# A change to a kernel

A Trainium2 kernel in raw Bass. Each change is traced through the code before it is run; then its result is given, and at the end why.

## The inputs

From the reference program:

~~~python
D_MODEL = 1024
BATCH = 1
SEQ = 256
DEPTH = 2
MLA_HEADS = 8
MLA_NOPE = 64
MLA_ROPE = 32
MLA_V = 64
Q_LORA = 384
KV_LORA = 256
ROPE_BASE = 10000.0
DSA_HEADS = 8
DSA_DIM = 64
IDX_HEADS = 8
IDX_DIM = 32
TOPK_MAX = 256
D_MIX = MLA_HEADS * MLA_V + DSA_HEADS * DSA_DIM
N_EXPERTS = 16
N_GROUPS = 4
EXPERTS_PER_GROUP = N_EXPERTS // N_GROUPS
TOP_K_EXPERTS = 2
GROUP_SCORE_K = 2
D_FF_EXPERT = 512
ALPHA = (2.0 * DEPTH) ** 0.25
BETA = (8.0 * DEPTH) ** -0.25
Q_BLOCK = 128
LN_EPS = 1e-5
RMS_EPS = 1e-6
SPLIT_SIZES = (Q_LORA, KV_LORA, MLA_ROPE, DSA_HEADS * DSA_DIM, DSA_DIM, DSA_DIM,
               IDX_HEADS * IDX_DIM, IDX_DIM, IDX_HEADS)
SPLIT_POINTS = tuple(int(v) for v in np.cumsum(SPLIT_SIZES)[:-1])
IN_COLS = int(sum(SPLIT_SIZES))
DSA_V_START = int(sum(SPLIT_SIZES[:5]))
N_A_LAYERS = DEPTH // 2
N_B_LAYERS = DEPTH - N_A_LAYERS
HG_HEADS = 8
HG_DIM = D_MODEL // HG_HEADS
HG_CHUNK = 32
SW_Q_HEADS = 16
SW_KV_HEADS = 4
SW_WINDOW = 128
REL_BUCKETS = 32
def setup_inputs(seed=0):
    out = dict(first_inputs(seed))
    for name, value in second_inputs(seed + 1).items():
        if name != "x":
            out[name + "_2"] = value
    return out
def setup_inputs(seed=0):
    import zlib
    import numpy as np
    out = dict(_drawn_inputs(seed))
    spreads = {}
    factors = {'q_norm_g': 8.0,
     'kv_norm_g': 8.0,
     'router_bias': 3.987,
     'hgrn_lb_logits_2': 4.801,
     'hgrn_gnorm_w_2': 30.892,
     'swa_sinks_2': 24.175,
     'rel_bias_2': 4.093,
     'ffn_conv_b_2': 8.0}
    for name, (base, spread) in spreads.items():
        noise = np.random.default_rng([zlib.crc32(name.encode()), seed]).standard_normal(out[name].shape)
        drawn = base * np.exp(spread * noise) if base else spread * noise
        out[name] = __import__('jax').numpy.asarray(drawn.astype(out[name].dtype))
    for name, factor in factors.items():
        out[name] = (out[name] * factor).astype(out[name].dtype)
    return out
~~~

## The kernel

This version passes the check below. Parts that the changes do not touch are left out, as marked.

~~~python
from contextlib import ExitStack
import numpy as np
import concourse.bass as bass
from concourse import mybir
from concourse.alu_op_type import AluOpType as ALU
F32 = mybir.dt.float32
F32R = mybir.dt.float32r
I32 = mybir.dt.int32
U32 = mybir.dt.uint32
ACT = mybir.ActivationFunctionType
AX = mybir.AxisListType
P = 128
T = 256
NT = T // P
D = 1024
KD = D // P
DEPTH = 2
# ... lines 18 to 23 left out
QK = NOPE + ROPE
# ... lines 25 to 57 left out
DOWN = GC // 2
IN_UNIT = [0, 10]
# ... lines 60 to 65 left out
        self.place, self.before, self.step, self.turns = place, before, 0, 1
# ... lines 67 to 88 left out
def const_arrays():
# ... lines 90 to 94 left out
    ident = np.eye(P, dtype=np.float32)
    before = np.triu(np.ones((P, P), np.float32), 1)
# ... lines 97 to 266 left out
def build(nc, io, out):
    W, J, freed, order = plan()
    with ExitStack() as ctx:
# ... lines 270 to 272 left out
        def sem(name):
            if name not in sems:
                sems[name] = ctx.enter_context(nc.semaphore(name))
            return sems[name]
# ... lines 277 to 279 left out
        bank = [ctx.enter_context(nc.psum_tensor(f"bank{b}", [P, 512], F32)) for b in range(8)]
# ... lines 281 to 283 left out
        x_high = sb("x_high", [P, KD, T], F32R)
        x_low = sb("x_low", [P, KD, T], F32R)
        w_high = [sb(f"w_high{c}", [P, 2, KD, P], F32R) for c in range(2)]
        w_low = [sb(f"w_low{c}", [P, 2, KD, P], F32R) for c in range(2)]
        x_tok = sb("x_tok", [P, NT, D])
        res = sb("res", [P, NT, D])
        with ExitStack() as routed:
            onehot, tok_high = (routed.enter_context(nc.sbuf_tensor(*n, F32R)) for n in (("onehot", [P, NT, E * CAP]), ("tok_high", [P, NT, D])))
        with ExitStack() as feed:
            g_high, g_low = ([feed.enter_context(nc.sbuf_tensor(f"{n}{c}", [P, 2, T], F32R)) for c in range(2)] for n in ("g_high", "g_low"))
        xT = sb("xT", [P, KD, T])
        ln_gb = sb("ln_gb", [P, 2, D])
        ident = sb("ident", [P, P])
# ... lines 297 to 299 left out
        causal, negdist, before = tables[:, 0:NK], tables[:, NK:2 * NK], tables[:, 2 * NK:2 * NK + P]
# ... lines 301 to 393 left out
        def loaded(eng, name, i=None):
            u = W[name]
            v = 16 * (u.before + 1)
            eng.wait_ge(slot_full[u.place], v if i is None else v + i * (16 * u.step))
            return u
        def reuse(pe, name, i=None):
            u = J[name]
            if u.before > 0:
                pe.wait_ge(bank_free[u.place], at(u, i))
            return bank[u.place]
        def done(ins, name):
            ins.then_inc(bank_full[J[name].place], 1)
        def produced(eng, name, i=None):
            eng.wait_ge(bank_full[J[name].place], at(J[name], i, 1))
            return bank[J[name].place]
        def drained(ins, name):
            ins.then_inc(bank_free[J[name].place], 1)
        def evacuated(eng, name, i=None):
            eng.wait_ge(bank_free[J[name].place], at(J[name], i, 1))
        class Chain:
            def __init__(self, eng, name):
                self.eng, self.sem, self.n, self.base = eng, sem(name), 0, None
            def __call__(self, ins):
                self.n += 1
                ins.then_inc(self.sem, 1)
                self.eng.wait_ge(self.sem, self.n if self.base is None else self.base + self.n)
# ... lines 420 to 492 left out
        def _(sp):
            last, begun = {}, set()
            sp.dma_start(ident[:, :], io["c_ident"]).then_inc(sem("ident_in"), 16)
            for t in range(NT):
                sp.dma_start(x_tok[:, t, :], io["x"][0, P * t:P * (t + 1), :]).then_inc(sem(f"x_in{t}"), 16)
            def stream(name, i=None):
# ... lines 499 to 517 left out
                if name[1] == "f2":
                    for a, b, o, landed in ((C_KR, C_KR + ROPE, 0, sem("kr_in")), (C_IK, IN_COLS, ROPE, slot_full[u.place])):
                        sp.dma_start(slot(u, KD, N_KI)[:, :, o:o + b - a], rows_of(name, io["w_in"][name[0], :, a:b], KD)).then_inc(landed, 16)
# ... lines 521 to 523 left out
            def overflow(l, body):
# ... lines 525 to 534 left out
                for i, n in enumerate(("ln2_g", "ln2_b")):
                    sp.dma_start(ln_gb[:, i, :], io[n][l].unsqueeze(0).to_broadcast([P, D])).then_inc(sem("ln2_rows"), 16)
# ... lines 537 to 554 left out
        def _(pool):
# ... lines 556 to 563 left out
            def norm_rows(k, g, b):
                if k:
                    pool.wait_ge(sem("ln_done"), 2 * k)
                pool.dma_start(ln_gb[:, 0, :], g.unsqueeze(0).to_broadcast([P, D])).then_inc(sem("ln_rows"), 16)
                pool.dma_start(ln_gb[:, 1, :], b.unsqueeze(0).to_broadcast([P, D])).then_inc(sem("ln_rows"), 16)
# ... lines 569 to 571 left out
            pool.dma_start(rbias[:, :], io["router_bias"].unsqueeze(0).to_broadcast([P, E])).then_inc(sem("router_in"), 16)
# ... lines 573 to 589 left out
            pool.dma_start(gnorm[:, :], io["hgrn_gnorm_w_2"].to_broadcast([P, P])).then_inc(sem("gnorm_in"), 16)
            pool.dma_start(sinks[:, 0, :], io["swa_sinks_2"].to_broadcast([P, SWQ])).then_inc(sem("sinks_in"), 16)
# ... lines 592 to 607 left out
            for li, m in enumerate(LEVELS):
                for s in range(2):
# ... lines 610 to 612 left out
                    chain(nc.gpsimd.tensor_tensor(Sd[:, :, 0, :], Sd[:, :, 0, :], Pd[:, :, 1, m - 1:m].to_broadcast([P, nb, m]), ALU.mult))
                    nc.gpsimd.tensor_tensor(Pd[:, :, 1, :], Pd[:, :, 1, :], Pd[:, :, 0, m - 1:m].to_broadcast([P, nb, m]), ALU.mult)\
                        .then_inc(sem("decays"), 1)
            evacuated(pool, (2, "rb"))
            pool.dma_start(skew.rearrange("p (h n) -> h p n", h=SWQ), bias_rows.unsqueeze(1).to_broadcast([SWQ, P, NK])).then_inc(sem("skew_out"), 16)
# ... lines 618 to 627 left out
            nc.gpsimd.tensor_tensor(F["bias"], F["bias"], F["band"].unsqueeze(1).to_broadcast([P, SWQ, NK]), ALU.add).then_inc(sem("bias_ready"), 1)
# ... lines 629 to 633 left out
        def _(act):
            link = Chain(act, "act_chain")
            act.dma_start(rep[:, :, :], io["c_rep"]).then_inc(sem("rep_in"), 16)
            for l in range(DEPTH):
                act.dma_start(gain_rows[5 * l:5 * l + 3, :], io["q_norm_g"][l].rearrange("(a p) -> a p", p=P)).then_inc(sem("gains_in"), 16)
                act.dma_start(gain_rows[5 * l + 3:5 * l + 5, :], io["kv_norm_g"][l].rearrange("(a p) -> a p", p=P)).then_inc(sem("gains_in"), 16)
            def copy(dst, src):
                return nc.scalar.activation(dst, src, ACT.Copy)
            def split_slot(l, name, n):
# ... lines 643 to 664 stand in the diff
                def half(t, g):
                    b = produced(act, (l, f"yxT{t}{g}"))
                    drained(copy(xT[:, 4 * g:4 * g + 4, P * t:P * (t + 1)], b[:, :].rearrange("p (c n) -> p c n", c=4)), (l, f"yxT{t}{g}"))
                std_of(2 * l, 0)
                half(0, 0)
                half(0, 1)
                std_of(2 * l, 1)
# ... lines 672 to 676 left out
            def split_out(l, j):
# ... lines 678 to 681 left out
                copy(ring_half(w_high, j), out_half(l, j)).then_inc(sem("high_ready"), 1)
            def softmax_heads(l, heads, probs, probsT, outT, sink=False):
                for p in range(heads // 2 + 4):
                    if 0 <= p - 4:
                        b = produced(act, (l, f"O{p - 4}"))
                        if l < DEPTH:
# ... lines 688 to 690 left out
                    for k in (2 * p, 2 * p + 1) if p < heads // 2 else ():
# ... lines 692 to 694 left out
                        for t in range(NT):
                            w = probs[:, k % 6, K0[t]:K0[t] + KEYS[t]]
                            last = nc.scalar.activation(w, w, ACT.Exp, bias=negmax[:, k, t:t + 1], scale=-1.0, accum_out=rowsum[:, k, t:t + 1])
# ... lines 698 to 704 stand in the diff
                drained(copy(A["ikdk"][:, 1, :], b[:, T:2 * T]), (l, "ikdk"))
                if l == 0:
                    act.dma_start(causal, io["c_causal"]).then_inc(sem("masks_in"), 16)
# ... lines 708 to 710 left out
                def squares(name, parts):
                    b = produced(act, (l, name))
                    for i, (dst, sq, g) in enumerate(parts):
# ... lines 714 to 719 left out
                _, last = squares("c", [(A["kvaT"][:, 1, :], 4, 4)])
                drained(last, (l, "c"))
                split_slot(l, "a", IN_UNIT[l] + 2)
                b = produced(act, (l, "iq"))
                drained(copy(A["iqT"], b[:, :].rearrange("p (c n) -> p c n", c=2)), (l, "iq"))
                split_slot(l, "b", IN_UNIT[l] + 3)
# ... lines 726 to 733 left out
                _, last = squares("a", [(A["qaT"][:, 0, :], 0, 0), (A["qaT"][:, 1, :], 1, 1)])
# ... lines 735 to 740 left out
                split_slot(l, "d", IN_UNIT[l] + 4)
                _, last = squares("b", [(A["qaT"][:, 2, :], 2, 2), (A["kvaT"][:, 0, :], 3, 3)])
                drained(last, (l, "b"))
                split_slot(l, "e", IN_UNIT[l] + 5)
# ... lines 745 to 747 left out
                for i, n in enumerate("de"):
# ... lines 749 to 752 left out
                for t in range(NT):
                    for h in range(2):
                        b = produced(act, (l, f"q{t}{h}"))
                        from_, to = (x.rearrange("p (j n) -> p j n", n=2 * QK) for x in (b[:, 0:384], A["q_tok"][:, t, 384 * h:384 * (h + 1)]))
                        copy(to[:, :, 0:QK], from_[:, :, 0:QK])
                        copy(to[:, :, QK:QK + ROPE], from_[:, :, QK + NOPE:2 * QK])
                        drained(copy(to[:, :, QK + ROPE:2 * QK], from_[:, :, QK:QK + NOPE]), (l, f"q{t}{h}"))
# ... lines 760 to 822 left out
            transposed_split(None, 0, "in", whole=True)
            for l in range(DEPTH):
                mixer(l)
                norm_and_transposed(l)
                experts(l)
# ... lines 828 to 833 stand in the diff
                def split_rows(n):
                    u = loaded(act, (2, rows_name(n)))
                    for ab in range(2):
                        half = slice(SLOT // 2 * ab, SLOT // 2 * (ab + 1))
                        copy(flat(w_high[n % 2])[:, half], slots[u.place][:, half]).then_inc(sem("high_ready"), 1)
# ... lines 839 to 882 left out
            def split_ffn(l, j, i, c):
                for ab, n in enumerate("ab"):
                    raw = slot(loaded(act, (l, f"F{n}{j}"), i), KD, 256)
                    copy(w_high[c][:, ab, :, :], raw[:, :, P * c:P * (c + 1)]).then_inc(sem("high_ready"), 1)
            def split_down(l, i):
# ... lines 888 to 890 left out
                for k in range(2):
                    half = slice(SLOT // 2 * k, SLOT // 2 * (k + 1))
                    copy(flat(w_high[i % 2])[:, half], slots[u.place][:, half]).then_inc(sem("high_ready"), 1)
# ... lines 894 to 934 left out
            transposed_split(5, 2, "z", whole=True)
# ... lines 936 to 956 left out
            for t in range(NT):
                std_of(7, t)
        @block.vector
        def _(dve):
            link = Chain(dve, "dve_chain")
# ... lines 962 to 972 stand in the diff
                            ins = V.scalar_tensor_tensor(res[:, t, cols], x_tok[:, t, cols], ALPHA, b[:, :], ALU.mult, ALU.add)
                            drained(ins, (l, f"{y}{t}{h}"))
                            evacuated(dve, (l, f"{y}{t}{h}"))
                        last = V.bn_stats(ln_stats[:, t, h, :], res[:, t, cols])
                    link(last)
                    V.bn_aggr(ln_mv[:, t, :], ln_stats[:, t, :, :].rearrange("p a b -> p (a b)")).then_inc(sem("ln_moments"), 1)
                    dve.wait_ge(sem("ln_moments"), 2 * k + t + 1)
                    if k in (1, 3):
                        dve.wait_ge(sem("ln2_rows"), 32 * (k // 2 + 1))
                    else:
                        dve.wait_ge(sem("ln_rows"), 32 * ([0, 2, 4, 5, 6, 7].index(k) + 1))
                    link(V.scalar_tensor_tensor(res[:, t, :], res[:, t, :], ln_mv[:, t, 0:1], ln_gb[:, 0, :], ALU.subtract, ALU.mult))
                    dve.wait_ge(sem("ln_root"), 2 * k + t + 1)
                    link(V.reciprocal(ln_std[:, t:t + 1], ln_std[:, t:t + 1]))
                    for h, ready in enumerate(("ln_half", "ln_done")):
                        cols = slice(512 * h, 512 * (h + 1))
                        V.scalar_tensor_tensor(x_tok[:, t, cols], res[:, t, cols], ln_std[:, t:t + 1], ln_gb[:, 1, cols], ALU.mult, ALU.add)\
                            .then_inc(sem(ready), 1)
# ... lines 991 to 1006 left out
            def copy_probs(l, p, probsT):
                for k in (2 * p, 2 * p + 1):
                    b = produced(dve, (l, f"T{k}"))
# ... lines 1010 to 1017 stand in the diff
                    drained(V.tensor_tensor(x_low[x], b[:, :].rearrange("p (c n) -> p c n", c=4), x_high[x].bitcast(F32), ALU.subtract), (l, f"{y}xT{t}{g}"))
            def low_slot(l, name, n, parts=range(2)):
                raw = slot(W[(l, name)], KD, 256)
                for ab in parts:
# ... lines 1022 to 1029 stand in the diff
                dve.wait_ge(sem("high_ready"), 2 * OUT_UNIT[l] + j + 1)
                V.tensor_tensor(ring_half(w_low, j), out_half(l, j), ring_half(w_high, j).bitcast(F32), ALU.subtract).then_inc(sem("split"), 1)
            def low_mix(l, j):
                b = produced(dve, (l, f"O{j}"))
                dve.wait_ge(sem("mix_high"), HEADS * l + j + 1)
# ... lines 1035 to 1042 stand in the diff
                    dve.wait_ge(sem("masks_in"), 64)
                evacuated(dve, (l, "dviw"))
                for h in range(IDX_HEADS):
# ... lines 1046 to 1060 left out
                low_slot(l, "d", IN_UNIT[l] + 4)
                for _ in range(2):
                    pick()
                low_slot(l, "e", IN_UNIT[l] + 5)
                for _ in range(2):
# ... lines 1066 to 1068 left out
                V.tensor_tensor(A["qaT"], A["qaT"], A["rstd"][:, 0:1, :].to_broadcast([P, 3, T]), ALU.mult).then_inc(sem("latents"), 1)
                V.tensor_tensor(A["kvaT"], A["kvaT"], A["rstd"][:, 1:2, :].to_broadcast([P, 2, T]), ALU.mult).then_inc(sem("latents"), 1)
                half = ROPE // 2
                cos, sin = rope_cs[:, :, 0:half], rope_cs[:, :, half:ROPE]
                kr, first, second = A["krt"], A["rt"][:, 0:2, :], A["rt"][:, 2:4, :]
                V.tensor_tensor(first[:, :, 0:half], kr[:, :, 0:half], cos, ALU.mult)
                V.tensor_tensor(first[:, :, half:ROPE], kr[:, :, 0:half], sin, ALU.mult)
                V.tensor_tensor(second[:, :, 0:half], kr[:, :, half:ROPE], sin, ALU.mult)
                link(V.tensor_tensor(second[:, :, half:ROPE], kr[:, :, half:ROPE], cos, ALU.mult))
                for o in (ROPE, NOPE):
                    V.tensor_tensor(A["kr_tok"][:, :, o:o + half], first[:, :, 0:half], second[:, :, 0:half], ALU.subtract)
                    last = V.tensor_tensor(A["kr_tok"][:, :, o + half:o + ROPE], first[:, :, half:ROPE], second[:, :, half:ROPE], ALU.add)
                last.then_inc(sem("kr_roped"), 1)
                dve.wait_ge(sem("kr_roped"), l + 1)
                for _ in range(4, TOPK // 8):
# ... lines 1084 to 1112 left out
                drained(V.tensor_copy(kT[ROPE:NOPE, :, 1, :], b[ROPE:NOPE, 0:T].unsqueeze(1).to_broadcast([ROPE, HEADS // 2, T])), (l, "krT"))
# ... lines 1114 to 1134 left out
            def route(l):
# ... lines 1136 to 1169 left out
                V.tensor_tensor(gates[:, :, :], gates[:, :, :], wsum[:, :].unsqueeze(2).to_broadcast([P, NT, E]), ALU.mult).then_inc(sem("gates_ready"), 1)
# ... lines 1171 to 1226 left out
                                last = V.tensor_tensor(B["S"][:, t, 0:P].rearrange("p (e s) -> p e s", e=2),
                                                       rank[:, t, two].unsqueeze(2).to_broadcast([P, 2, CAP]),
                                                       pos[:, :].unsqueeze(1).to_broadcast([P, 2, CAP]), ALU.is_equal)
# ... lines 1230 to 1247 left out
                    V.tensor_copy(most[:, 3:4], most[:, 0:1]).then_inc(over(l, "done"), 1)
# ... lines 1249 to 1254 left out
            def recurrent():
# ... lines 1256 to 1264 left out
                V.tensor_tensor(lb[:, 0:2, :], lb[:, 0:2, :], lb[:, 2:3, :].to_broadcast([P, 2, 8]), ALU.subtract).then_inc(sem("lb_shifted"), 1)
# ... lines 1266 to 1272 left out
                def low_rows(n):
                    u = W[(2, rows_name(n))]
                    for ab in range(2):
                        half = slice(SLOT // 2 * ab, SLOT // 2 * (ab + 1))
                        dve.wait_ge(sem("high_ready"), 2 * (HG_UNIT + 8 + n) + ab + 1)
                        V.tensor_tensor(flat(w_low[n % 2])[:, half], slots[u.place][:, half], flat(w_high[n % 2])[:, half].bitcast(F32), ALU.subtract)\
                            .then_inc(sem("split"), 1)
# ... lines 1280 to 1301 left out
                def weigh_gates(h):
# ... lines 1303 to 1306 left out
                    link(V.tensor_tensor(g, g, gnorm[:, :].unsqueeze(1).unsqueeze(1).to_broadcast([P, NT, 4, P]), ALU.mult))
                for li, m in enumerate(LEVELS + [P]):
# ... lines 1309 to 1330 left out
                for t in range(NT):
# ... lines 1332 to 1335 left out
                    for s in range(2):
                        evacuated(dve, (2, f"R{t}{s}"))
                        o = C["O"][:, t, 512 * s:512 * (s + 1)].rearrange("p (h n) -> p h n", n=HG_DIM)
                        V.tensor_tensor(o, o, sums_of(t)[:, 4 * s:4 * s + 4].unsqueeze(2).to_broadcast([P, 4, P]), ALU.mult).then_inc(sem("recur_out"), 1)
                dve.wait_ge(sem("recur_out"), 4)
            def split_ffn(l, j, i, c):
                before_ = 2 * (FFN_UNIT[l] + c + (2 * STEPS - 2 if i is None else 2 * j)) + (0 if i is None else 8 * i)
                for ab, n in enumerate("ab"):
                    raw = slot(W[(l, f"F{n}{j}")], KD, 256)
                    dve.wait_ge(sem("high_ready"), before_ + (ab + 1))
                    V.tensor_tensor(w_low[c][:, ab, :, :], raw[:, :, P * c:P * (c + 1)], w_high[c][:, ab, :, :].bitcast(F32), ALU.subtract)\
                        .then_inc(sem("split"), 1)
            def low_down(l, i):
                raw = slots[W[(l, f"Fw{i}")].place]
                for k in range(2):
                    half = slice(SLOT // 2 * k, SLOT // 2 * (k + 1))
                    dve.wait_ge(sem("high_ready"), 2 * (FFN_UNIT[l] + 2 * STEPS + i) + k + 1)
                    V.tensor_tensor(flat(w_low[i % 2])[:, half], raw[:, half], flat(w_high[i % 2])[:, half].bitcast(F32), ALU.subtract).then_inc(sem("split"), 1)
# ... lines 1354 to 1360 stand in the diff
                    base = (l - 2) * STEPS + (STEPS - 1 if i is None else j)
                    more = 0 if i is None else 2 * i
                    w = F["cws"][:, j % 2, :].rearrange("p (k a c) -> p k a c", k=4, a=2)
                    if i is None:
# ... lines 1365 to 1388 left out
                    for c in range(2):
# ... lines 1390 to 1393 left out
                        if i is None:
# ... lines 1395 to 1404 left out
                step(2, None, None)
                for i in range(2, DOWN):
                    low_down(l, i)
# ... lines 1408 to 1414 stand in the diff
            dve.wait_ge(sem("sinks_in"), 16)
            link(V.tensor_scalar(sinks[:, 1, :], sinks[:, 0, :], -1.0, None, ALU.mult))
            low_tokens(2, "z", 4)
# ... lines 1418 to 1420 left out
            for p in range(SWQ // 2 + 2):
                for k in (2 * p, 2 * p + 1) if p < SWQ // 2 else ():
                    softmax_scores(3, k, G["prob"], SWD ** -0.5, G["bias"][:, k, :], sink=True)
                if 1 <= p <= SWQ // 2:
                    reciprocals(3, p - 1, sink=True)
                if p >= 2:
# ... lines 1427 to 1433 stand in the diff
        def _(pe):
            mm = nc.tensor.matmul
            def product(dst, lhs, rhs, n):
                for c in range(n):
                    last = mm(dst, lhs(c), rhs(c), start=(c == 0), stop=(c == n - 1))
                return last
            def tok(t):
                return slice(P * t, P * (t + 1))
# ... lines 1442 to 1454 stand in the diff
                for p in range(n // 2 + 3):
                    if p < n // 2:
                        bs = [reuse(pe, (l, f"S{2 * p + i}")) for i in range(2)]
                        for t in range(NT):
                            for i in range(2):
                                last = score(2 * p + i, t, bs[i][:, K0[t]:K0[t] + KEYS[t]])
                                if t == NT - 1:
                                    done(last, (l, f"S{2 * p + i}"))
                    if p >= 3:
# ... lines 1464 to 1467 left out
                        for c, t in enumerate((0, 0, 1)):
# ... lines 1469 to 1473 left out
                    if 0 <= p - 2 < n // 2:
                        j = p - 2
                        pe.wait_ge(sem("probs_ready"), pairs_before[l] + j + 1)
                        for k in (2 * j, 2 * j + 1):
                            b = reuse(pe, (l, f"T{k}"))
                            for c in range(3):
                                last = nc.tensor.transpose(b[:, tok(c)], probs[:, k % 6, tok(c)], ident[:, :])
                            done(last, (l, f"T{k}"))
            def project_out(l, y, mixT, names):
# ... lines 1483 to 1490 stand in the diff
            def split_out(l):
                bs = [[reuse(pe, (l, f"y{t}{h}")) for h in range(2)] for t in range(NT)]
                def block(j, t, h):
                    c, dst = slice(512 * h, 512 * (h + 1)), bs[t][h][:, :]
                    high, low = (ring_half(w, j)[:, c] for w in (w_high, w_low))
                    mm(dst, x_high[:, j, tok(t)], high, start=(j == 0), stop=False)
                    mm(dst, x_high[:, j, tok(t)], low, start=False, stop=False)
                    last = mm(dst, x_low[:, j, tok(t)], high, start=False, stop=(j == KD - 1))
                    if j == KD - 1:
                        done(last, (l, f"y{t}{h}"))
                    return last
                def ready(j):
                    evacuated(pe, (l, f"O{j}"))
                    pe.wait_ge(sem("split"), 2 * OUT_UNIT[l] + j + 1)
                for j in range(4):
                    ready(j)
# ... lines 1507 to 1510 left out
                for j, h in ((4, 0), (5, 0), (6, 0), (4, 1), (5, 1), (7, 0), (6, 1), (7, 1)):
                    if h == 0:
                        ready(j)
# ... lines 1514 to 1517 left out
            def split_product(dst, high, low):
                for k in range(KD):
                    mm(dst, high[:, k, :], x_high[:, k, :], start=(k == 0), stop=False)
                    mm(dst, high[:, k, :], x_low[:, k, :], start=False, stop=False)
                    last = mm(dst, low[:, k, :], x_high[:, k, :], start=False, stop=(k == KD - 1))
                return last
            def passes(dst, n, ab, kinds, t=None, first=False, last=False):
                x = slice(0, T) if t is None else tok(t)
                d = dst[:, T * ab:T * (ab + 1)] if t is None else dst[:, T * ab + P * t:T * ab + P * (t + 1)]
                for k in range(KD):
                    for kind in kinds:
                        weight = (w_low if kind == "w" else w_high)[n % 2][:, ab, k, :]
                        ins = mm(d, weight, (x_low if kind == "x" else x_high)[:, k, x], start=(first and k == 0 and kind == "h"),
                                 stop=(last and k == KD - 1 and kind == kinds[-1]))
                return ins
            def transposes_out(l, y):
                for t in range(NT):
                    for g in range(2):
                        evacuated(pe, (l, f"{y}xT{t}{g}"))
            def narrow(l, t):
                pe.wait_ge(sem("x_whole"), 4 * l + 2 * t + 2)
                if t == 0:
                    s2 = slot(loaded(pe, (l, "f2")), KD, N_KI)
                    pe.wait_ge(sem("kr_in"), 16 * (l + 1))
                    b = reuse(pe, (l, "ikdk"))
                else:
                    s2, b = slot(W[(l, "f2")], KD, N_KI), bank[J[(l, "ikdk")].place]
                product(b[0:N_KI, tok(t)], lambda c: s2[:, c, :], lambda c: xT[:, c, tok(t)], KD)
                return b
            def pair(l, name, n):
                b = reuse(pe, (l, name))
                for i in range(2):
                    pe.wait_ge(sem("split"), 2 * n + i + 1)
                    last = split_product(b[:, T * i:T * (i + 1)], w_high[n % 2][:, i, :, :], w_low[n % 2][:, i, :, :])
# ... lines 1552 to 1560 stand in the diff
                pair(l, "iq", IN_UNIT[l] + 1)
                b = reuse(pe, (l, "dviw"))
                evacuated(pe, (l, "ikdk"))
                for t in range(NT):
                    nc.tensor.transpose(b[:, tok(t)], A["ikdk"][:, 1, tok(t)], ident[:, :])
                for t in range(NT):
                    o = T + N_KI * t
                    last = nc.tensor.transpose(b[:, o:o + N_KI], A["ikdk"][0:N_KI, 0, tok(t)], ident[0:N_KI, 0:N_KI])
# ... lines 1569 to 1573 left out
                mm(b[:, 0:T], rep[IK, 0, :], A["ikdk"][IK, 0, :], start=True, stop=True)
                done(mm(b[:, T:2 * T], rep[0:HD, 1, :], A["ikdk"][0:HD, 1, :], start=True, stop=True), (l, "rep"))
                pair(l, "a", IN_UNIT[l] + 2)
# ... lines 1577 to 1584 left out
                pair(l, "b", IN_UNIT[l] + 3)
# ... lines 1586 to 1590 left out
                pair(l, "d", IN_UNIT[l] + 4)
                pair(l, "e", IN_UNIT[l] + 5)
# ... lines 1593 to 1600 left out
                for t in range(NT):
                    last = nc.tensor.transpose(b[0:QK, tok(t)], A["kr_tok"][:, t, :], ident[:, :])
# ... lines 1603 to 1684 left out
            def experts(l):
                def tokens(j, n):
                    b = reuse(pe, (l, f"G{j}{n}"))
                    for i in range(2):
                        parts = [(x, t) for t in range(NT) for x in (tok_high, tok_low)]
# ... lines 1690 to 1693 left out
                def first_tokens():
                    bs = [reuse(pe, (l, f"G0{n}")) for n in range(4)]
                    busy(bs[0], 2)
                    def parts(n, i, some):
# ... lines 1698 to 1721 left out
                def pair(p):
# ... lines 1723 to 1726 left out
                    bs = [reuse(pe, (l, f"Hg{p}")), reuse(pe, (l, f"Hu{p}"))]
# ... lines 1728 to 1762 left out
                    bs = [reuse(pe, (l, f"Y{h}{p}")) for h in range(2)]
# ... lines 1764 to 1824 left out
            def recurrent():
# ... lines 1826 to 1833 left out
                pe.wait_ge(sem("x_high_ready"), 4 * DEPTH + 4)
                for ab in range(2):
                    pe.wait_ge(sem("high_ready"), 2 * n + ab + 1)
                    passes(b, n, ab, "h", first=True)
                    pe.wait_ge(sem("split"), 2 * n + ab + 1)
# ... lines 1839 to 1846 left out
                for li in range(len(LEVELS) + 1):
# ... lines 1848 to 1865 left out
                    high, low = (flat(w[li % 2]).rearrange("p (c n) -> p c n", c=4) for w in (w_high, w_low))
                    for c in range(4):
                        if c % 2 == 0:
                            pe.wait_ge(sem("split"), 2 * (HG_UNIT + 8 + li) + c // 2 + 1)
                        for t in range(NT):
                            dst, k = bank[J[names[t]].place][:, :], 4 * g + c
                            mm(dst, x_high[:, k, tok(t)], high[:, c, :], start=(k == 0), stop=False)
                            mm(dst, x_low[:, k, tok(t)], high[:, c, :], start=False, stop=False)
                            last = mm(dst, x_high[:, k, tok(t)], low[:, c, :], start=False, stop=(k == KD - 1))
                            if k == KD - 1:
# ... lines 1876 to 1897 left out
                def transposed(t):
                    for i in (2 * t, 2 * t + 1):
                        pe.wait_ge(sem("recur_out"), i + 1)
                        b = reuse(pe, (2, f"hoT{i}"))
                        for c in range(4):
                            last = nc.tensor.transpose(b[:, tok(c)], C["O"][:, t, tok(4 * (i % 2) + c)], ident[:, :])
                        done(last, (2, f"hoT{i}"))
                us = [loaded(pe, (2, f"ho{i}")) for i in range(4)]
                transposed(0)
                for t in range(NT):
# ... lines 1908 to 1915 stand in the diff
                        if t == 0 and h == 0:
# ... lines 1917 to 1949 stand in the diff
                        before_ = 2 * (FFN_UNIT[l] + c + (2 * STEPS - 2 if i is None else 2 * j)) + (0 if i is None else 8 * i)
                        b = reuse(pe, (l, f"U{j}{c}"), i)
                        for ab in range(2):
                            pe.wait_ge(sem("split"), before_ + (ab + 1))
                            last = split_product(b[:, T * ab:T * (ab + 1)], w_high[c][:, ab, :, :], w_low[c][:, ab, :, :])
# ... lines 1955 to 1960 left out
                bs = [[reuse(pe, (l, f"z{t}{h}")) for h in range(2)] for t in range(NT)]
                def unit(i, tiles, halves=range(2)):
                    gh, gl = g_high[i % 2], g_low[i % 2]
                    high, low = (flat(w[i % 2]).rearrange("p (k n) -> p k n", k=2) for w in (w_high, w_low))
                    pe.wait_ge(sem("g_low"), (l - 2) * DOWN + i + 1)
                    for k in range(2):
                        first, final = i == 0 and k == 0, i == DOWN - 1 and k == 1
                        pe.wait_ge(sem("split"), 2 * (FFN_UNIT[l] + 2 * STEPS + i) + k + 1)
                        for t in tiles:
                            for h in halves:
                                mm(bs[t][h][:, :], gh[:, k, tok(t)], high[:, k, 512 * h:512 * (h + 1)], start=first, stop=False)
                            for h in halves:
                                mm(bs[t][h][:, :], gh[:, k, tok(t)], low[:, k, 512 * h:512 * (h + 1)], start=False, stop=False)
                            for h in halves:
                                last = mm(bs[t][h][:, :], gl[:, k, tok(t)], high[:, k, 512 * h:512 * (h + 1)], start=False, stop=final)
# ... lines 1976 to 1991 left out
            def values(t):
# ... lines 1993 to 1996 left out
                pe.wait_ge(sem("x_whole"), 4 * DEPTH + 2 * t + 2)
                return product(b[:, T * t:T * (t + 1)], lambda c: xT[:, c, tok(t)], lambda c: slot(u, KD, 256)[:, c, :], KD)
            transpose_tile(2, "z", 0, normed(5))
# ... lines 2000 to 2040 left out
~~~

## The check

Each version is built for the chip and then run in the instruction-level simulator with its race detector on. The run must end, and the outputs must be finite and agree with the reference within bounds. A version can fail by a data race, a semaphore race, a deadlock, NaN or inf, wrong values, a read of memory that it has not written, or a refusal by the build. The simulator fills memory that was never written with NaN and refuses most reads of bytes that still belong to an earlier tile.

## Change 1, to the kernel above

~~~diff
--- before.py
+++ after.py
@@ -643,22 +643,25 @@
                 raw = slot(loaded(act, (l, name)), KD, 256)
                 for ab in range(2):
                     copy(w_high[n % 2][:, ab, :, :], raw[:, :, P * ab:P * (ab + 1)]).then_inc(sem("high_ready"), 1)
-            def split_first(l):
-                for i, name in enumerate(("f1", "c")):
+            def split_first(l, parts=range(2)):
+                for i, name in ((i, ("f1", "c")[i]) for i in parts):
                     copy(w_high[0][:, i, :, :], slot(loaded(act, (l, name)), KD, P)).then_inc(sem("high_ready"), 1)
             def std_of(k, t):
                 act.wait_ge(sem("ln_moments"), 2 * k + t + 1)
                 nc.scalar.activation(ln_std[:, t:t + 1], ln_mv[:, t, 1:2], ACT.Sqrt, bias=eps[:, 0:1]).then_inc(sem("ln_root"), 1)
             def transposed_split(k, l, y, whole=False):
-                for t in range(NT):
-                    if k is not None:
-                        std_of(k, t)
-                    for g in range(2 if whole else 0):
-                        b = produced(act, (l, f"{y}xT{t}{g}"))
-                        copy(xT[:, 4 * g:4 * g + 4, P * t:P * (t + 1)], b[:, :].rearrange("p (c n) -> p c n", c=4)).then_inc(sem("x_whole"), 1)
+                def copies(t, to, ready):
                     for g in range(2):
                         b = produced(act, (l, f"{y}xT{t}{g}"))
-                        copy(x_high[:, 4 * g:4 * g + 4, P * t:P * (t + 1)], b[:, :].rearrange("p (c n) -> p c n", c=4)).then_inc(sem("x_high_ready"), 1)
+                        copy(to[:, 4 * g:4 * g + 4, P * t:P * (t + 1)], b[:, :].rearrange("p (c n) -> p c n", c=4)).then_inc(sem(ready), 1)
+                for t in range(NT):
+                    if k is not None and (t == 0 or not whole):
+                        std_of(k, t)
+                    if whole:
+                        copies(t, xT, "x_whole")
+                    if k is not None and whole and t == 0:
+                        std_of(k, 1)
+                    copies(t, x_high, "x_high_ready")
             def high_rows(t):
                 copy(grouped(tok_high, t), spread(x_tok, t)).then_inc(sem("tok_high"), 1)
             def norm_and_transposed(l):
@@ -698,7 +701,7 @@
                         if k % 2:
                             last.then_inc(sem("exp_done"), 1)
             def mixer(l):
-                split_first(l)
+                split_first(l, [1] if l else range(2))
                 split_slot(l, "iq", IN_UNIT[l] + 1)
                 b = produced(act, (l, "ikdk"))
                 copy(A["ikdk"][0:N_KI, 0, :], b[0:N_KI, 0:T])
@@ -828,6 +831,8 @@
                 overflow(l)
                 if l == DEPTH - 1:
                     split_slot(2, "hq0", HG_UNIT)
+                else:
+                    split_first(l + 1, [0])
                 transposed_split(2 * l + 1, l, "m", whole=l < DEPTH - 1)
             def recurrent():
                 names = [f"h{n}{i}" for n in "qf" for i in range(4)]
@@ -962,11 +967,9 @@
             V = nc.vector
             b = produced(dve, (0, "gains"))
             drained(V.tensor_copy(gains[:, :], b[:, 0:10]), (0, "gains"))
-            def norm(k, l, y, from_psum, low_between=None):
+            def norm(k, l, y, from_psum):
                 for t in range(NT):
                     for h in range(2):
-                        if t and h and low_between is not None:
-                            low_tokens(l, y, low_between, [0])
                         cols = slice(512 * h, 512 * (h + 1))
                         if from_psum:
                             b = produced(dve, (l, f"{y}{t}{h}"))
@@ -1010,8 +1013,8 @@
                     if k >= 4:
                         produced(dve, (l, f"O{k // 2 - 2}"))
                     drained(V.tensor_copy(probsT[:, k % 4, :], b[:, 0:NK]), (l, f"T{k}"))
-            def low_tokens(l, y, times_before, tiles=range(NT)):
-                for n, (t, g) in ((2 * t + g, (t, g)) for t in tiles for g in range(2)):
+            def low_tokens(l, y, times_before):
+                for n, (t, g) in enumerate((t, g) for t in range(NT) for g in range(2)):
                     dve.wait_ge(sem("x_high_ready"), 4 * times_before + n + 1)
                     x = (slice(None), slice(4 * g, 4 * g + 4), slice(P * t, P * (t + 1)))
                     b = produced(dve, (l, f"{y}xT{t}{g}"))
@@ -1022,8 +1025,8 @@
                     dve.wait_ge(sem("high_ready"), 2 * n + ab + 1)
                     V.tensor_tensor(w_low[n % 2][:, ab, :, :], raw[:, :, P * ab:P * (ab + 1)], w_high[n % 2][:, ab, :, :].bitcast(F32), ALU.subtract)\
                         .then_inc(sem("split"), 1)
-            def low_first(l):
-                for i, name in enumerate(("f1", "c")):
+            def low_first(l, parts=range(2)):
+                for i, name in ((i, ("f1", "c")[i]) for i in parts):
                     dve.wait_ge(sem("high_ready"), 2 * IN_UNIT[l] + i + 1)
                     V.tensor_tensor(w_low[0][:, i, :, :], slot(W[(l, name)], KD, P), w_high[0][:, i, :, :].bitcast(F32), ALU.subtract).then_inc(sem("split"), 1)
             def low_out(l, j):
@@ -1035,8 +1038,10 @@
                 drained(V.tensor_tensor(x_low[:, j, :], b[:, 0:T], x_high[:, j, :].bitcast(F32), ALU.subtract), (l, f"O{j}"))
             def mixer(l):
                 work, causal_, iw = A["work"], causal, A["iw"]
+                if l:
+                    low_first(l, [0])
                 low_tokens(*((l - 1, "m") if l else (0, "in")), l)
-                low_first(l)
+                low_first(l, [1] if l else range(2))
                 for n, name in enumerate(("iq", "a", "b")):
                     low_slot(l, name, IN_UNIT[l] + 1 + n)
                 if l == 0:
@@ -1354,7 +1359,7 @@
                 dve.wait_ge(sem("g_high"), (l - 2) * DOWN + i + 1)
                 V.tensor_tensor(g_low[i % 2][:, :, :], F["gT"][:, 2 * i:2 * i + 2, :], g_high[i % 2][:, :, :].bitcast(F32), ALU.subtract).then_inc(sem("g_low"), 1)
             def feed_forward(l):
-                low_tokens(l, "y", 2 * (l - DEPTH) + 3, [1])
+                low_tokens(l, "y", 2 * (l - DEPTH) + 3)
                 evacuated(dve, (l, "cw"))
                 cw = F["cw"].rearrange("p k (a n) -> p k a n", a=2)
                 def step(j, i, following):
@@ -1408,7 +1413,7 @@
             recurrent()
             for c in range(2):
                 split_ffn(2, 0, 0, c)
-            norm(4, 2, "y", True, 3)
+            norm(4, 2, "y", True)
             feed_forward(2)
             names = ["kv0"] + [f"sq{i}" for i in range(4)]
             norm(5, 2, "z", True)
@@ -1427,7 +1432,7 @@
                     copy_probs(3, p - 2, G["probT"])
             for c in range(2):
                 split_ffn(3, 0, 0, c)
-            norm(6, 3, "y", True, 5)
+            norm(6, 3, "y", True)
             feed_forward(3)
             norm(7, 3, "z", True)
         @block.tensor
@@ -1442,13 +1447,19 @@
             def busy(b, n):
                 for _ in range(n):
                     mm(b[:, :], ident[:, :], ident[:, :].unsqueeze(1).to_broadcast([P, 4, P]), start=True, stop=True)
+            FILL = {("m", 0): 12, ("y", 1): 7}
             def transpose_tile(l, y, t, ready):
+                if (y, t) in FILL:
+                    busy_half(reuse(pe, (l, f"{y}xT{t}1")), FILL[(y, t)])
                 for g in range(2):
                     ready(t, g)
                     b = reuse(pe, (l, f"{y}xT{t}{g}"))
                     for c in range(4):
                         last = nc.tensor.transpose(b[:, P * c:P * (c + 1)], x_tok[:, t, P * (4 * g + c):P * (4 * g + c + 1)], ident[:, :])
                     done(last, (l, f"{y}xT{t}{g}"))
+            def busy_half(b, n):
+                for _ in range(n):
+                    mm(b[:, 0:T], ident[:, :], ident[:, :].unsqueeze(1).to_broadcast([P, 2, P]), start=True, stop=True)
             def normed(k):
                 return lambda t, g: pe.wait_ge(sem(("ln_half", "ln_done")[g]), 2 * k + t + 1)
             def heads(l, n, score, value, probs, probsT):
@@ -1483,8 +1494,6 @@
                 us = [loaded(pe, (l, n)) for n in names]
                 for t in range(NT):
                     for h in range(2):
-                        if t and h:
-                            transpose_tile(l, y, 0, normed(6))
                         b = reuse(pe, (l, f"{y}{t}{h}"))
                         done(product(b[:, :], lambda c: mixT[:, c, tok(t)],
                                      lambda c: slot(us[c // 2], 2, 1024)[:, c % 2, 512 * h:512 * (h + 1)], KD), (l, f"{y}{t}{h}"))
@@ -1552,9 +1561,15 @@
                 done(last, (l, name))
             def mixer(l):
                 b = narrow(l, 1)
+                pe.wait_ge(sem("split"), 2 * IN_UNIT[l] + 1)
+                pe.wait_ge(sem("x_high_ready"), 4 * (l + 1))
+                for k in range(KD):
+                    mm(b[:, T:2 * T], w_high[0][:, 0, k, :], x_high[:, k, :], start=(k == 0), stop=False)
+                    mm(b[:, T:2 * T], w_low[0][:, 0, k, :], x_high[:, k, :], start=False, stop=False)
                 transposes_out(*((l - 1, "m") if l else (0, "in")))
-                pe.wait_ge(sem("split"), 2 * IN_UNIT[l] + 1)
-                done(split_product(b[:, T:2 * T], w_high[0][:, 0, :, :], w_low[0][:, 0, :, :]), (l, "ikdk"))
+                for k in range(KD):
+                    last = mm(b[:, T:2 * T], w_high[0][:, 0, k, :], x_low[:, k, :], start=False, stop=(k == KD - 1))
+                done(last, (l, "ikdk"))
                 b = reuse(pe, (l, "c"))
                 pe.wait_ge(sem("split"), 2 * IN_UNIT[l] + 2)
                 done(split_product(b[:, 0:T], w_high[0][:, 1, :, :], w_low[0][:, 1, :, :]), (l, "c"))
@@ -1908,8 +1923,6 @@
                     for i in (2 * t, 2 * t + 1):
                         evacuated(pe, (2, f"hoT{i}"))
                     for h in range(2):
-                        if t and h:
-                            transpose_tile(2, "y", 0, normed(4))
                         b = reuse(pe, (2, f"y{t}{h}"))
                         done(product(b[:, :], lambda c: C["mixT"][:, c, tok(t)],
                                      lambda c: slot(us[c // 2], 2, 1024)[:, c % 2, 512 * h:512 * (h + 1)], KD), (2, f"y{t}{h}"))
@@ -1917,33 +1930,28 @@
                             transposed(1)
             def next_x(l, y, k):
                 n, before_x = FFN_UNIT[l], 4 * (2 * (l - DEPTH) + 3)
-                bs = [reuse(pe, (l, "U00"), 0)]
-                pe.wait_ge(sem("x_high_ready"), before_x + 2)
-                for g in range(2):
-                    evacuated(pe, (l, f"{y}xT0{g}"))
-                for ab in range(2):
-                    pe.wait_ge(sem("split"), 2 * n + ab + 1)
-                    passes(bs[0], n, ab, "hwx", 0, first=True, last=True)
-                bs.append(reuse(pe, (l, "U01"), 0))
-                pe.wait_ge(sem("split"), 2 * (n + 1) + 1)
-                passes(bs[1], n + 1, 0, "hwx", 0, first=True, last=True)
-                transpose_tile(l, y, 1, normed(k))
-                pe.wait_ge(sem("split"), 2 * (n + 1) + 2)
-                passes(bs[1], n + 1, 1, "hwx", 0, first=True, last=True)
+                for t in range(NT):
+                    transpose_tile(l, y, t, normed(k))
                 b = reuse(pe, (l, "cw"))
                 pe.wait_ge(sem("cw_in"), 48 * (l - 1))
+                busy_half(b, 1)
                 for i in range(2):
                     last = nc.tensor.transpose(b[:, 88 * i:88 * (i + 1)], (conv_taps if l == DEPTH else F["cw_rows"])[0:88, i, :], ident[0:88, 0:88])
                 done(last, (l, "cw"))
+                b = reuse(pe, (l, "U00"), 0)
                 pe.wait_ge(sem("x_high_ready"), before_x + 4)
-                for c in range(2):
-                    for ab in range(2):
-                        passes(bs[c], n + c, ab, "hw", 1, first=True)
-                        if c == 0 and ab == 0:
-                            for g in range(2):
-                                evacuated(pe, (l, f"{y}xT1{g}"))
-                        last = passes(bs[c], n + c, ab, "x", 1, last=True)
-                    done(last, (l, f"U0{c}"))
+                for ab in range(2):
+                    pe.wait_ge(sem("split"), 2 * n + ab + 1)
+                    passes(b, n, ab, "hw", first=True)
+                    if ab == 0:
+                        transposes_out(l, y)
+                    last = passes(b, n, ab, "x", last=True)
+                done(last, (l, "U00"))
+                b = reuse(pe, (l, "U01"), 0)
+                for ab in range(2):
+                    pe.wait_ge(sem("split"), 2 * (n + 1) + ab + 1)
+                    last = split_product(b[:, T * ab:T * (ab + 1)], w_high[1][:, ab, :, :], w_low[1][:, ab, :, :])
+                done(last, (l, "U01"))
             def feed_forward(l):
                 def step(j, i):
                     for c in range(2):
~~~

### Trace

1. The hunks, in order.
- H1, ScalarE: `split_first` takes `parts`. In `transposed_split` with `whole`, `std_of(k, 1)` moves between tile 0's `xT` copies and its `x_high` copies. Touches `ln_std`, `ln_moments`, `ln_root`.
- H2, H3, ScalarE: for layer 1 the `f1` copy into `w_high[0][:, 0]` moves from `mixer(1)` to before `transposed_split(1, 0, "m")`. Touches `high_ready` and the weight slot.
- H4, H5, H8 to H10, VectorE: `low_between` goes, and `feed_forward` runs `low_tokens` over both tiles.
- H6, H7, VectorE: `low_first(1, [0])` moves ahead of `low_tokens`. Touches `w_low[0][:, 0]` and `split`.
- H11, TensorE: filler matmuls `busy_half` into columns 0:T of bank `{y}xT{t}1` for ("m", 0) and ("y", 1).
- H12, H14, TensorE: the early `transpose_tile(l, "y", 0, ...)` leaves the output projections.
- H13, TensorE: the `ikdk` product splits into `x_high` passes, then `x_low` passes.
- H15, TensorE: `next_x` transposes both tiles, adds a filler in bank `cw`, then computes `U00` and `U01` over all T.

2. H1 applies to k = 1 (l = 0, "m") and k = 5 ("z"). Can the earlier `std_of(k, 1)` block for ever? It needs `ln_moments >= 2k + 2`. VectorE raises that in tile 1 of `norm`, after tile 0's `ln_done`, which needs only `ln_root >= 2k + 1` from `std_of(k, 0)`. For k = 5, tile 1 also needs `produced(z10)` and `produced(z11)`, and TensorE issues `unit` before `transpose_tile(2, "z", 0, normed(5))`. Nothing there needs `x_high_ready`. The two roots write different columns of `ln_std` in the order 0, 1, so `ln_root` counts as before. With k None no root is issued.

3. H2, H3, counts. Layer 1 needs `high_ready` 21 for `f1` and 22 for `c` (`2 * IN_UNIT[1] + i + 1`, IN_UNIT[1] = 10). `transposed_split` does not raise `high_ready`, and `split_first` was the first statement of `mixer`. The `f1` copy is still increment 21 and `c` is 22.

4. H3, write after read on `w_high[0][:, 0]`. The last printed readers in layer 0 are the `split_out` matmuls through `ring_half`. ScalarE passes `norm_and_transposed(0)` first, whose `std_of(0, 1)` needs `ln_moments >= 2`, raised after VectorE's `produced` on all four `y` banks. Those `done` marks sit on the j = 7 blocks, and the Trainium skill, TensorE: Matmul & The Clock Gate, states that matmuls complete in program order. Whether `experts` uses `w_high` lies in lines left out. The printed code already puts `split_slot(2, "hq0", HG_UNIT)` at this same position for the last layer, after the same waits of `experts` and `overflow`. The `loaded(act, (1, "f1"))` wait stays with the copy. What frees that slot is in `stream`, which is left out.

5. H6, H7. `low_first(1, [0])` waits for `high_ready >= 21`, reads the slot and `w_high[0][:, 0]`, and raises `split` to 21. `low_tokens` does not raise `split`, so part 1 is still 22. Increment 21 comes before ScalarE's `std_of(1, 0)`, which VectorE's `norm(1)` needs, so the wait is met on arrival. The write to `w_low[0]` follows VectorE's own `produced` on the `y` banks.

6. H13, data. `x_high_ready >= 4(l + 1)`: the "in" split gives 1 to 4, and layer 0's "m" split gives 5 to 8, so 4 and 8 cover both tiles. This agrees with `low_tokens`, `4 * times_before + n + 1`. The `x_low` reads come after `transposes_out`, which waits on the `drained` marks carried by the `x_low` subtractions. Is there a cycle at l = 0? VectorE now must finish `low_tokens` before `split` reaches 1, and it needs only banks TensorE produced before `narrow(0, 1)`. All three terms, high·high, low·high and high·low, remain.

7. H13, written-bits. `narrow` finishes its `start` groups in columns 0:T first. The Trainium skill, PSUM — Partial Sum Buffer, says `first_mm` clears the bits of the whole bank on the written quadrants but no data. The new group has one `start` at k = 0 and no other matmul comes between its parts, since `transposes_out` holds only waits. The sum accumulates correctly.

8. H11. Shapes: `ident` [128, 128] against a moving operand of 2 × 128 = 256 columns into `b[:, 0:T]`, fp32 into PSUM, within one bank. `reuse` waits on `bank_free` when `u.before > 0`, so the earlier reader has drained. The four transposes then overwrite all 512 columns before `done`. The new point is that the `reuse` of `xT{t}1` precedes the g = 0 transposes. For ("m", 0) the bank's earlier tenant must be freed without `mxT00`. The expert banks are drained in `experts`, and tile 0's `ln_done` needs only `std_of(k, 0)`. Neither needs `mxT00`. For ("y", 1), only `next_x` calls `transpose_tile`, in layers 2 and 3. The bank assignment in `plan()` is left out. `busy_half` is defined before any call runs.

9. H4, H5, H8 to H10, H12, H14. Layer 2: TensorE produces `y00` to `y11`, then transposes tile 0 after `ln_half >= 9` and `ln_done >= 9`, and tile 1 after 10. VectorE's `norm(4)` no longer waits on `x_high_ready`. `low_tokens(2, "y", 3)` waits for 13, 14, 15, 16; layer 3 has times_before 5 and 21 to 24. The removed call carried the waits for n = 0, 1, and the full loop now has them. ScalarE for a split that is not whole runs `std_of(4, 0)`, tile 0 copies, `std_of(4, 1)`, tile 1 copies, and TensorE supplies tile 0 before needing tile 1's norm.

10. Bank order against an unchanged `plan()`. Two orders change. `yxT00` and `yxT01` now follow `y11`. If they shared its bank as the earlier tenant, `y11` would wait for ever; in the passing code `yxT0g` is drained only inside `norm` at `t and h`, directly before `produced(y11)`, so such sharing was possible in principle. `U00` and `U01` now follow `yxT1g` and `cw`. In the passing code those were open while `yxT1g` and `cw` were written, so they hold different banks. A wait of `yxT1g` on `yxT0g`'s drain would need `low_tokens`, which follows `norm` tile 1, itself independent of TensorE by then. Of these two orders, the only sharing that could hang is `y11` after `yxT0g`, and `plan()` is left out.

11. H15. `x_high` overwrite in layer 3: ScalarE copies after `produced(yxT)`, now later than all projection matmuls. `U00`: `before_x + 4` is 16 and 24. For ab = 0, `passes "hw"` starts at k = 0 kind "h", and "x" follows `transposes_out` and stops at k = 7. The ab = 1 `start` comes after ab = 0 is complete, in columns T:2T. `split` waits `2n + 1` to `2n + 4` match `split_ffn(l, 0, 0, c)`, which VectorE issues before `norm`. The `cw` filler follows `reuse`, and the transposes overwrite columns 0:176 with 88 columns each. The filler fills 176:256 with finite values.

12. Weighing. No printed line shows a certain fault. The counts of `high_ready`, `split`, `x_high_ready` and `ln_root` are unchanged, and every accumulation group has one `start`. The riskiest new access is the filler write into `{y}xT{t}1`, closed by `reuse(pe, (l, f"{y}xT{t}1"))`, followed by the early `x_high` read, closed by `pe.wait_ge(sem("x_high_ready"), 4 * (l + 1))`. A deadlock over bank order or a race on `w_high[0]` would depend on omitted lines. The forecast is a pass.

Verdict before the run: it passes the check (chance of passing: 73 in 100).

### Result

The version passed the check. It also gave the right result on a Trainium2 chip.

## Why change 1 passed

A near version failed with a data race:

~~~text
PsumBankConflict: PSUM bank conflict (core 0): Activation READ(bank7) and the earlier PE WRITE(bank7) both use PSUM bank 7, partitions 0-31, and nothing orders them: the earlier instruction is PE instruction #3447 and engine Activation is only synchronized with PE instructions through #3446.
Prior Instruction I-10095 :  PE Matmult out=[dt.float32@bank7_set+256:[[512, 128], [1, 256]]] in=[dt.float32@ident_set:[[128, 128], [0, 2], [1, 128]], dt.float32@ident_set:[[128, 128], [1, 128]]] start_tensor_calc=True stop_tensor_calc=True tile_size=(128, 128) tile_position=(0, 0) 
[cut]
~~~

From that version to this one:

~~~diff
--- before.py
+++ after.py
@@ -1450,9 +1450,9 @@
             FILL = {("m", 0): 12, ("y", 1): 7}
             def transpose_tile(l, y, t, ready):
+                if (y, t) in FILL:
+                    busy_half(reuse(pe, (l, f"{y}xT{t}1")), FILL[(y, t)])
                 for g in range(2):
+                    ready(t, g)
                     b = reuse(pe, (l, f"{y}xT{t}{g}"))
-                    if g == 0:
-                        busy_half(b, FILL.get((y, t), 0))
-                    ready(t, g)
                     for c in range(4):
                         last = nc.tensor.transpose(b[:, P * c:P * (c + 1)], x_tok[:, t, P * (4 * g + c):P * (4 * g + c + 1)], ident[:, :])
@@ -1935,8 +1935,8 @@
                 b = reuse(pe, (l, "cw"))
                 pe.wait_ge(sem("cw_in"), 48 * (l - 1))
+                busy_half(b, 1)
                 for i in range(2):
                     last = nc.tensor.transpose(b[:, 88 * i:88 * (i + 1)], (conv_taps if l == DEPTH else F["cw_rows"])[0:88, i, :], ident[0:88, 0:88])
                 done(last, (l, "cw"))
-                busy_half(b[:, T:2 * T], 1)
                 b = reuse(pe, (l, "U00"), 0)
                 pe.wait_ge(sem("x_high_ready"), before_x + 4)
~~~

The easiest place to break was a filler matmul in a bank that another engine reads. In `next_x`, `busy_half(b, 1)` stands after `reuse(pe, (l, "cw"))` and before the two transposes, the last of which carries `done(last, (l, "cw"))`. The Trainium skill, TensorE: Matmul & The Clock Gate, states that matmuls complete in program order, so that increment also covers the filler.

The near version issued `busy_half(b[:, T:2 * T], 1)` after `done`. The message's I-10095 matches it: output `bank7_set+256`, 256 columns wide, from `ident` repeated twice. It is PE instruction #3447, while ScalarE is synchronized only through #3446, likely the transpose carrying `done`. The ScalarE read is likely the copy out of `cw`, whose lines are left out.

The transposes fill columns 0:176 and that filler wrote 256:512, so the two regions are disjoint. That gives no protection: the Trainium skill, PSUM — Partial Sum Buffer, states that two engines on one bank × quadrant collide even at different addresses, and the printed part of the message faults the pair by bank and partitions alone. The near version on a chip: not run.

The trace in hindsight. Steps 8 and 11 decided it, but step 11 closed the `cw` filler on `reuse` and on overwritten columns. It never said that the filler precedes `done`, the order the near version broke.

Step 2, "needs only `ln_root >= 2k + 1`", is false: tile 0 also waits for `ln2_rows >= 32` (k = 1) or `ln_rows >= 128` (k = 5). Step 8's "needs only `std_of(k, 0)`" omits the row wait too: `ln2_rows >= 32` for k = 1 and `ln2_rows >= 64` for k = 3. Step 6's "now must finish `low_tokens`" is wrong only in "now": `low_tokens` already preceded `low_first`. Its "needs only banks TensorE produced" is false: `low_tokens` and `low_first` also wait for ScalarE's `x_high_ready` and `high_ready`.

Steps 4, 8 and 10 rested on left-out lines. The run ended with no race reported, which settles the `y11` bank-order and `w_high[0]` doubts for this check.

To carry over. When a change adds filler matmuls into a PSUM bank that another engine reads, check that each one is issued after the wait that frees the bank and before the matmul that carries the bank's ready increment. Writing columns the reader does not use gives no protection within one bank and quadrant.
